# A change to a kernel

A Trainium2 kernel in raw Bass. Each change is traced through the code before it is run; then its result is given, and at the end why.

## The inputs

From the reference program:

~~~python
D_MODEL = 1024
BATCH = 1
SEQ = 512
DEPTH = 1
GRID_W = 64
HEAD_DIM = 64
N_HEADS_DIL = 8
N_HEADS_NA = 8
WIDTH_DIL = N_HEADS_DIL * HEAD_DIM
WIDTH_NA = N_HEADS_NA * HEAD_DIM
DIL_PATTERNS = ((128, 1), (512, 4), (2048, 16))
QUERY_BLOCK = 64
NA_ROWS_MAX = 8
NA_COLS = 16
T5_BUCKETS = 32
T5_MAX_DISTANCE = 1024
D_FF = 2816
CONV_WIDTH = 3
RMS_EPS = 1e-6
IN_SPLITS = (WIDTH_DIL, WIDTH_DIL, WIDTH_DIL, WIDTH_NA, WIDTH_NA, WIDTH_NA, D_MODEL, D_MODEL)
IN_COLS = sum(IN_SPLITS)
DEPTH_2 = 2
CTX_LEN = 256
N_BRANCH = 3
BRANCH_W = 1024
Q_BLOCK = 128
EPS = 1e-6
ROPE_BASE = 10000.0
NEG_INF = -1e30
MLA_HEADS = 8
MLA_NOPE = 64
MLA_ROPE = 32
MLA_V = 128
MLA_Q_RANK = 384
MLA_KV_RANK = 256
DIFF_HEADS = 8
DIFF_HD = 64
DIFF_V = 2 * DIFF_HD
SWA_HEADS = 16
SWA_KV_HEADS = 4
SWA_GROUP = SWA_HEADS // SWA_KV_HEADS
SWA_HD = 64
WINDOW = 128
D_IN = sum(IN_SPLITS_2)
_drawn_inputs = setup_inputs
def setup_inputs(seed=0):
    out = dict(first_inputs(seed))
    for name, value in second_inputs(seed + 1).items():
        if name != "x":
            out[name + "_2"] = value
    return out
def setup_inputs(seed=0):
    import zlib
    import numpy as np
    out = dict(_drawn_inputs(seed))
    spreads = {}
    factors = {'g_mix': 8.0,
     'g_ffn': 3.898,
     'conv_b': 8.0,
     'g_final': 2.714,
     'b_mod_2': 5.188,
     'norm_g_2': 5.635,
     'mla_q_norm_2': 8.0,
     'mla_kv_norm_2': 8.0,
     'diff_lq1_2': 2.911,
     'diff_lk1_2': 8.0,
     'diff_lk2_2': 6.283,
     'diff_subln_2': 8.0,
     'swa_sink_2': 8.0,
     'final_norm_2': 2.865}
    for name, (base, spread) in spreads.items():
        noise = np.random.default_rng([zlib.crc32(name.encode()), seed]).standard_normal(out[name].shape)
        drawn = base * np.exp(spread * noise) if base else spread * noise
        out[name] = __import__('jax').numpy.asarray(drawn.astype(out[name].dtype))
    for name, factor in factors.items():
        out[name] = (out[name] * factor).astype(out[name].dtype)
    return out
~~~

## The kernel

This version passes the check below. Parts that the changes do not touch are left out, as marked.

~~~python
import math
from contextlib import ExitStack
import numpy as np
import concourse.bass as bass
from concourse import mybir
F32 = mybir.dt.float32
F32R = mybir.dt.float32r
ACT = mybir.ActivationFunctionType
ALU = mybir.AluOpType
AXX = mybir.AxisListType.X
D = 1024
NK = D // 128
LAT = 512
CTX = 256
TOK = LAT + CTX
# ... lines 16 to 21 left out
C_SQ, C_SK, C_SV = 3744, 4768, 5024
# ... lines 23 to 70 left out
class Stage:
    def __init__(self, kind, **kw):
        self.kind = kind
        self.p = kw
        self.base = {}
    def __getitem__(self, key):
        return self.p.get(key)
    def at(self, base):
        self.base = dict(base)
# ... lines 80 to 85 left out
def plan():
# ... lines 87 to 93 left out
        cq = l == 0
# ... lines 95 to 102 left out
        swa = Stage("units", name="swa", n=8, nh=2, nn=0, subs=1, items=2 * ni, chunks=nc, unroll=1, **com)
# ... lines 104 to 108 left out
    def add(s, **kw):
        for k, v in kw.items():
            now[k] = now.get(k, 0) + v
    keys = ("h n square added square_mm rstd scaled high low_row lat_sq lat_ss lat_rs lat_ri lat_sp lat_n rinv spread fin down_ev x_t mm_ev rope_in rope_mm roped q_mm k_mm k_out q_out kv_ev kv_low vt_in vt_mm v_ev z_ev tanh swap_q swap_k z_scaled scores maxed exped normed "
# ... lines 113 to 118 left out
    for i, s in enumerate(st):
        s.base = dict(now)
# ... lines 121 to 132 left out
        elif k == "units":
# ... lines 134 to 137 left out
            add(s, h=n * s["nh"], n=n * s["nn"], scores=n * subs * s["items"], maxed=n * subs * s["items"],
                exped=n * subs * s["items"], normed=n * subs * (1 if s["name"] in SCALED_LAST else s["items"]), rl_mm=n * (s["name"] in SCALED_LAST), transposed=n * subs * s["chunks"] * (2 if s["name"] in TWIN else 1),
                pt_act=n * evacs(s), pt_dve=n * evacs(s), o_done=n * subs, y=n * subs)
            add(s, rope_in=n, qk_low=n, **({} if s["first"] else dict(qk_high=n)))
            if s["name"] in ("dil", "na"):
                add(s, vt_in=n, vt_mm=n, v_ev=n, bias=n * (16 if s["name"] == "dil" else 64), mod_copy=n * s["nn"], mod_sum=n * s["nn"])
            if s["name"] == "mla":
# ... lines 145 to 150 stand in the diff
            add(s, h=16 * s["subs"], tanh=8 * s["subs"], merged=8 * s["subs"], y_low=8, y_high=8, y_round=4)
        elif k == "out":
# ... lines 153 to 160 left out
            s.p["h_end"] = now["h"] + 22
            add(s, h=22, f_high=10, f_low=10, down_ev=8)
# ... lines 163 to 169 stand in the diff
    rounds = n // unroll
    if rounds > 1:
# ... lines 172 to 180 left out
def program(nc, w, out, scratch_t5, scratch_na, rows_t5, rows_na):
    stages, totals = plan()
    ctx = ExitStack()
    with ctx:
        def sb(name, shape, dt=F32):
            return ctx.enter_context(nc.sbuf_tensor(name, shape, dt))
        XT = sb("xT", [128, NK, LAT])
        HR = sb("h_high", [128, NK, TOK], F32R)
        HL = sb("h_low", [128, NK, TOK], F32R)
        lay = ExitStack()
        YH = lay.enter_context(nc.sbuf_tensor("y_high", [128, NK, TOK], F32R))
        YL = lay.enter_context(nc.sbuf_tensor("y_low", [128, NK, TOK], F32R))
        lay.close()
        YM = sb("y_and_merged", [128, 24 * TOK])
        Y = YM[:, 0:NK * TOK].rearrange("p (k t) -> p k t", k=NK)
# ... lines 196 to 202 left out
        Q = sb("qT", [128, TOK])
        KB = YM[:, 8 * TOK:12 * TOK].rearrange("p (a t) -> p a t", a=4)
        QH = sb("q_high", [128, TOK], F32R)
        QL = sb("q_low", [128, TOK], F32R)
        KH = sb("k_high", [128, TOK], F32R)
        KL = sb("k_low", [128, TOK], F32R)
# ... lines 209 to 214 stand in the diff
        ident = sb("ident", [128, 128])
        ones = sb("ones", [128, 128])
        TAB = {k: sb(k, list(w["const_" + k].shape)) for k in
               ("colmask", "cos_hd", "sin_hd", "cos_mla", "sin_mla", "rot_hd", "rot_mla")}
# ... lines 219 to 239 left out
        PS = ctx.enter_context(nc.psum_tensor("ps", [128, 4096], F32))
        def bank(b, n=512, lo=0):
            return PS[:, 512 * b + lo:512 * b + lo + n]
# ... lines 243 to 263 left out
        def sem(name):
            return ctx.enter_context(nc.semaphore(name))
        S = {k: sem("s_" + k) for k in totals if k not in ("h", "n")}
# ... lines 267 to 270 left out
        s_h = sem("s_split_done")
# ... lines 272 to 290 left out
        win2 = [w["w_in_2"][l].rearrange("(k p) m -> p k m", p=128) for l in range(2)]
# ... lines 292 to 302 left out
        def cnt(s, key, t, per, off):
            return t * per + (s.base[key] + off)
# ... lines 305 to 311 left out
        def load_split(sp, s, t, per, off, parts):
            if not isinstance(t, int) or s.base["h"] + t * per + off >= 2:
                sp.wait_ge(s_low, cnt(s, "h", t, per, off - 1))
            k = slot(s, "h", off) if not isinstance(t, int) else (s.base["h"] + t * per + off) % 2
            for dst, src in parts:
                sp.dma_start(WRAW[:, k, dst[0], dst[1]], src).then_inc(s_raw[k], 16)
        def cols(wv, c0, n=128, at=0):
            return [((slice(4 * a, 4 * a + 4), slice(at, at + n)), wv[:, 4 * a:4 * a + 4, bass.ds(c0, n)]) for a in (1, 0)]
# ... lines 320 to 328 left out
        def sp_setup(sp, s):
            def rows(dst0, tile, src):
# ... lines 331 to 377 left out
        def sp_swap(sp, s, t, per, off):
# ... lines 379 to 385 left out
            sp.wait_ge(S["rope_in"], cnt(s, "rope_in", t, per, off + 1))
# ... lines 387 to 390 left out
        def sp_stage(sp, s):
# ... lines 392 to 394 left out
            elif k == "units":
# ... lines 396 to 430 left out
                elif name == "diff":
                    def body(t, u, i):
                        for j, c in enumerate((C_DQ, C_DK, C_DV, C_Z + 1024)):
# ... lines 434 to 439 stand in the diff
                        load_split(sp, s, t, 2, 3, cols(win2[l], i * 128 + (C_Z + 2048 + 128)))
                        sp_swap(sp, s, t, 1, 1)
                    load_split(sp, s, 0, 2, 1, cols(win2[l], C_Z + 2048))
# ... lines 443 to 476 left out
            elif k == "down":
                for b in range(22):
                    hf, kb = b % 2, b // 2
                    load_split(sp, s, 0, 0, b, [((slice(4 * a, 4 * a + 4), slice(0, 128)),
                                                 wdown[:, 2 * kb + a, hf * 512:hf * 512 + 512].rearrange("p (m d) -> p m d", d=128)) for a in range(2)])
            elif k == "pre":
                for j in range(5):
# ... lines 484 to 490 stand in the diff
        def act_high(act, s, t, per, off, nk=NK):
            k = raw_slot(s, t, per, off)
            g = s.base["h"] + off + (t * per if isinstance(t, int) else 2)
            if s["h_end"] is not None and isinstance(t, int) and g >= s["h_end"]:
                return
            act.wait_ge(s_raw[k], half(s, "h", t, per, off) * 32 + 32)
            if g >= 2:
                act.wait_ge(s_h, cnt(s, "h", t, per, off - 1))
            act.activation(WR[:, k, 0:nk], WRAW[:, k, 0:nk], ACT.Copy).then_inc(s_high, 1)
        def dve_low(dve, s, t, per, off, nk=NK):
            k = raw_slot(s, t, per, off)
            g = s.base["h"] + off + (t * per if isinstance(t, int) else 2)
            if s["h_end"] is not None and isinstance(t, int) and g >= s["h_end"]:
                return
            dve.wait_ge(s_high, cnt(s, "h", t, per, off + 1))
            nc.vector.tensor_tensor(WL[:, k, 0:nk], WRAW[:, k, 0:nk], WR[:, k, 0:nk].bitcast(F32), ALU.subtract).then_inc(s_low, 1)
        def mm(*a, **kw):
            return nc.tensor.matmul(*a, **kw)
        def split_steps(pe, s, t, per, off, m, groups, high=HR, low=HL, k0=0, nk=NK, ready=None, since=0):
            k = raw_slot(s, t, per, off)
            pe.wait_ge(s_low, cnt(s, "h", t, per, off + 1))
            last = None
            for lo, n, ps in groups:
                for kc in range(nk):
                    if ready is not None and lo == 0:
                        pe.wait_ge(S[ready], s.base[ready] - since + k0 + kc + 1)
                    trio = [(WR[:, k, kc, 0:m], high[:, k0 + kc, lo:lo + n]), (WR[:, k, kc, 0:m], low[:, k0 + kc, lo:lo + n]),
                            (WL[:, k, kc, 0:m], high[:, k0 + kc, lo:lo + n])]
                    for j, (a, b) in enumerate(trio):
                        last = mm(ps, a, b, start=kc == 0 and j == 0, stop=kc == nk - 1 and j == 2)
                    if kc < nk - 1 or lo != groups[-1][0]:
                        yield
            last.then_inc(s_h, 1)
            yield
        def pe_split(*a, **kw):
            for _ in split_steps(*a, **kw):
                pass
        def pe_rows_two(pe, s, per, pairs, ready):
# ... lines 529 to 538 left out
            for kc in range(NK):
                pe.wait_ge(S[ready], s.base[ready] - 8 + kc + 1)
# ... lines 541 to 563 left out
        def mod_block(pe, s, t, per, off, c, b, at=0):
# ... lines 565 to 567 left out
        def act_mod(act, s, t, per, off, b, at=0):
# ... lines 569 to 576 left out
        def tgroups(b, ctxq, m=128):
            g = [(0, LAT, PS[0:m, 512 * b:512 * b + 512])]
            if ctxq:
                g.append((LAT, CTX, PS[0:m, 512 * b + 512:512 * b + 768]))
            return g
# ... lines 582 to 588 left out
        def items_of(s, i, sub):
# ... lines 590 to 614 left out
            rows = {"mla": [slice(0, 96)], "diff": [slice(0, 64), slice(64, 128)]}[name]
# ... lines 616 to 630 left out
        def chunks_of(s, i, sub):
# ... lines 632 to 638 left out
            if name == "swa":
                for c in (4, 5, 0, 1, 2, 3):
                    qts = [0, 1, 2, 3] if c >= 4 else [q for q in (c - 1, c, c + 1) if 0 <= q < 4]
                    pair = []
# ... lines 643 to 661 left out
            for c in range(4):
                tiles = [P4[:, q, 128 * c:128 * c + 128] for q in range(4)]
                res.append((tiles, v(c), PS[r, 5 * 512:6 * 512], False, c == 3))
            if cq:
                for c in range(2):
                    res.append(([PC[:, qt, 128 * c:128 * c + 128] for qt in range(2)], v(4 + c), PS[r, 7 * 512:7 * 512 + 256], c == 0, c == 1))
            assert len(res) == s["chunks"]
# ... lines 669 to 674 stand in the diff
                return min(max(n_side - TAIL, 0) * (group + 1) // (groups - 1), max(n_side - TAIL, 0))
            return max(n_side - TAIL, 0) * (group + 1) // groups
        def pe_scores(pe, s, t, u, i, sub, side, n_side):
            per, n = s["unroll"] * s["subs"], s["items"]
            size = 2 if paired(s) else 1
            if s["name"] == "swa":
                if i:
                    pe.wait_ge(S["z_scaled"], cnt(s, "z_scaled", t, per, u))
                else:
                    pe.wait_ge(S["y"], s.base["y"])
            else:
                pe.wait_ge(S["y"], cnt(s, "y", t, per, u * s["subs"] + sub))
            its = items_of(s, i, sub)
            for group in range(n // size):
                o = (u * s["subs"] + sub) * n + group * size
                if group * size >= 2:
                    freed = s["first"] or "mask" in its[group * size - 1]
                    key = "maxed" if freed else "exped"
                    pe.wait_ge(S[key], cnt(s, key, t, per * n, o - 2 + size))
                here = [(its[group * size + e], 2048 + 1024 * ((group * size + e) % 2)) for e in range(size)]
                mms = here[0][0]["mms"]
                for g, (lo, nn, k0) in enumerate(mms):
                    for e, (qx, kx) in enumerate(TERMS):
                        for it, b in here:
                            r = it["rows"]
                            last = mm(PS[:, b + lo:b + lo + nn], qx[r, it["q"]:it["q"] + 128], kx[r, k0:k0 + nn], start=e == 0,
                                      stop=e == 2, skip_group_check=True)
                            if e == 2 and g == len(mms) - 1:
                                last.then_inc(S["scores"], 1)
                few(side, done_by(s, n_side, group) - (done_by(s, n_side, group - 1) if group else 0))
            for _ in side:
                pass
        def act_exps(act, s, t, u, i, sub, splits, after=lambda idx: None):
            n, per = s["items"], s["unroll"] * s["subs"] * s["items"]
            for idx, it in enumerate(items_of(s, i, sub)):
                o = (u * s["subs"] + sub) * n + idx
                for at, args in splits:
                    if at == idx:
                        act_high(act, *args)
                act.wait_ge(S["maxed"], cnt(s, "maxed", t, per, o + 1))
                b = 2048 + 1024 * (idx % 2)
                src = it["dst"] if s["first"] or "mask" in it else PS[:, b + it["lo"]:b + it["hi"]]
                if s["name"] == "swa" and idx == n - 1:
                    for j in range(2):
                        h = 2 * i + j
                        act.activation(SE[:, j:n:2], NM[:, j:n:2], ACT.Exp, bias=SK[:, s["l"], h:h + 1])
                act.activation(it["dst"], src, ACT.Exp, bias=NM[:, idx:idx + 1], accum_out=SL[:, idx:idx + 1]).then_inc(S["exped"], 1)
                after(idx)
        def dve_softmax(dve, s, t, u, i, sub, splits, after=lambda idx: None):
# ... lines 724 to 812 left out
        def pe_values(pe, s, t, u, i, sub, beside=lambda: None, side=iter(()), first=0, n_side=1):
# ... lines 814 to 821 left out
            def product(c):
                tiles, v, o, start, stop = chs[c]
                key = "pt_act" if c % 2 == act_parity(s) else "pt_dve"
# ... lines 825 to 890 left out
        def evac_twin(eng, s, t, u, i, j, after=lambda c: None):
# ... lines 892 to 903 left out
        def evac_pt(eng, s, t, u, i, sub, which, after=None):
# ... lines 905 to 916 left out
        def evac_cols(s, b, dst, cq, rows=slice(0, 128)):
            res = [(dst[rows, 0:LAT], PS[rows, 512 * b:512 * b + 512])]
            if cq:
                res.append((dst[rows, LAT:TOK], PS[rows, 512 * b + 512:512 * b + 768]))
            return res
# ... lines 922 to 1013 left out
                pe_split(pe, s, t, 2, u, 128, tgroups(2, s["cq"]))
            elif name == "diff":
                pe.wait_ge(S["rope_in"], cnt(s, "rope_in", t, ui, u + 1))
                pe_split(pe, s, t, 4, 3, 128, tgroups(2, s["cq"]))
# ... lines 1018 to 1053 left out
        def act_qk_high(act, s, t, u, i):
# ... lines 1055 to 1061 left out
            rows = slice(0, 96) if name == "mla" else slice(0, 128)
# ... lines 1063 to 1068 left out
        def dve_qk_low(dve, s, t, u, i):
# ... lines 1070 to 1078 left out
            rows = slice(0, 96) if name == "mla" else slice(0, 128)
# ... lines 1080 to 1151 left out
            nc.vector.tensor_copy(VB[:, 0:nt, 0:128], PS[:, 0:128 * nt].rearrange("p (a d) -> p a d", d=128)).then_inc(S["v_ev"], 1)
# ... lines 1153 to 1179 left out
        def dve_output(dve, s, t, u, i, sub):
# ... lines 1181 to 1202 left out
            if name == "diff":
# ... lines 1204 to 1206 left out
                v.drain()
# ... lines 1208 to 1210 left out
                v.drain()
# ... lines 1212 to 1216 left out
            v.drain()
# ... lines 1218 to 1251 left out
        def moved(s):
            m = Stage(s.kind, **s.p)
            m.base = dict(s.base)
            for key, per in (("h", s["nh"]), ("n", s["nn"]), ("v_ev", 1), ("vt_in", 1), ("vt_mm", 1), ("z_ev", 1), ("q_out", 1), ("q_mm", 1), ("rope_in", 1), ("tanh", 1), ("kv_ev", 1), ("kv_low", 1),
# ... lines 1256 to 1261 stand in the diff
                return []
            if name == "swa":
                return [(0, (s, t, 2, 2))]
            return [(0, (nxt, t, s["nh"], 1)), (side_plan(s)[1], (nxt, t, s["nh"], 2))]
        def pe_units(pe, s):
            name = s["name"]
            nxt = moved(s)
# ... lines 1269 to 1278 left out
            def swa_z(t, u, i):
                if i > 0:
                    pe.wait_ge(S["z_ev"], cnt(s, "z_ev", t, 1, u))
                else:
                    pe.wait_ge(S["v_turned"], s.base["v_turned"])
                yield from split_steps(pe, s, t, 2, 1, 128, tgroups(2, s["cq"]))
# ... lines 1285 to 1290 stand in the diff
            def mla_z(t, u, i):
                pe.wait_ge(S["kv_low"], cnt(s, "kv_low", t, 2, u + 1))
                yield from split_steps(pe, s, t, 2, u, 128, tgroups(2, s["cq"]))
            def mla_side(t, u, i):
                yield from mla_z(t, u, i)
                yield from qk_steps(pe, nxt, t, u, i + 1, True)
            def z_taken(t, u):
                pe.wait_ge(S["z_ev"], cnt(s, "z_ev", t, 1, u + 1))
# ... lines 1299 to 1317 left out
            def step(t, u, i):
# ... lines 1319 to 1338 left out
                values = v_steps(pe, nx, nt, nu, ni)
# ... lines 1340 to 1355 left out
            def epilogue(t, u, i):
                wait_q(t, u)
                if name == "swa":
# ... lines 1359 to 1364 stand in the diff
                    for _ in late_mods(i, (0,)):
                        pass
# ... lines 1367 to 1369 left out
                    mod_flush(s["nn"] * s["n"] - 1)
# ... lines 1371 to 1393 left out
        def act_units(act, s):
            name = s["name"]
            nxt = moved(s)
# ... lines 1397 to 1423 left out
            def step(t, u, i):
# ... lines 1425 to 1460 left out
                if s["first"]:
                    for e in range(3, s["nn"]):
                        act_mod(act, s, i, s["nn"], e, 1, 384)
# ... lines 1464 to 1470 stand in the diff
                    act_proj_z(act, s, t, u, i)
                    evac_twin(act, s, t, u, i, 0)
                    return
                if s["first"]:
                    act_mod(act, s, i, s["nn"], 0, 1, 384)
                    evac_twin(act, s, t, u, i, 0, beside(i))
                else:
                    evac_pt(act, s, t, u, i, 0, act_parity(s))
                if s["first"]:
# ... lines 1480 to 1486 stand in the diff
                epilogue(7, 0, 7)
            else:
                units(act, s, prologue, step, epilogue)
        def dve_bias(dve, s, i):
# ... lines 1491 to 1493 left out
            if s["name"] == "na":
# ... lines 1495 to 1497 left out
                nc.vector.drain()
        def dve_units(dve, s):
            name = s["name"]
            nxt = moved(s)
# ... lines 1502 to 1516 left out
            def step(t, u, i):
# ... lines 1518 to 1538 left out
                if name == "diff":
                    dve_proj_v(dve, nxt, t, u, i + 1)
                dve_output(dve, s, t, u, i, 0)
                if name != "diff":
                    dve_proj_v(dve, nx, nt, nu, ni)
                if name != "mla":
# ... lines 1545 to 1551 stand in the diff
                    dve_proj_z(dve, s, t, u, i)
                    evac_twin(dve, s, t, u, i, 1)
# ... lines 1554 to 1566 left out
            if name == "na":
# ... lines 1568 to 1570 left out
                nc.vector.drain()
# ... lines 1572 to 1625 left out
            for tt in range(tiles_of(s["ctx"])):
# ... lines 1627 to 1634 left out
        def act_norm(act, s):
            nk = s["nk"]
# ... lines 1637 to 1652 left out
            nt = tiles_of(s["ctx"])
# ... lines 1654 to 1663 left out
        def dve_norm(dve, s):
# ... lines 1665 to 1677 left out
            nt = tiles_of(s["ctx"])
# ... lines 1679 to 1685 left out
            def low(kc):
# ... lines 1687 to 1708 left out
            return tiles_of(g == 1 or s["cq"])
# ... lines 1710 to 1757 left out
        def dve_sum_low(dve, s, kc):
            nn = TOK if s["ctx"] else LAT
            dve.wait_ge(S["m_high"], s.base["m_high"] + kc + 1)
            nc.vector.tensor_tensor(HL[:, kc, 0:nn], M[:, kc, 0:nn], HR[:, kc, 0:nn].bitcast(F32), ALU.subtract).then_inc(S["m_low"], 1)
        def pe_stage(pe, s):
            k, l = s.kind, s["l"]
            if k == "setup":
# ... lines 1765 to 1773 left out
                for kc in range(NK):
                    if kc >= 4:
                        pe.wait_ge(S["mm_ev"], kc - 3)
# ... lines 1777 to 1797 left out
            elif k == "merge":
                subs = s["subs"]
                nk = 4 if subs == 2 else 8
                def body(t, u, i):
                    for j in range(subs):
                        off = u * subs + j
                        gb = j if subs == 2 else 0
                        if s.base["tanh"] + off > 0 or not isinstance(t, int):
                            pe.wait_ge(S["tanh"], cnt(s, "tanh", t, 2, off if subs == 2 else u))
# ... lines 1807 to 1822 stand in the diff
            elif k == "out":
                if s["ctx"]:
# ... lines 1825 to 1831 left out
                    pe_split(pe, s, t, 2, u, 128, tgroups(2 * u, s["ctx"]), ready="m_low" if isinstance(i, int) and i == 0 else None)
# ... lines 1833 to 1855 left out
            elif k == "down":
                for b in range(22):
# ... lines 1858 to 1873 left out
                    last.then_inc(s_h, 1)
            elif k == "pre":
                pe_rows_two(pe, s, 0, (tgroups(0, s["cq"]), tgroups(2, s["cq"])), "low_row")
                for j in range(2, 6):
                    pe.wait_ge(S["mm_ev"], s.base["mm_ev"] + 8 + j - 1)
                    m = 96 if j == 5 else 128
                    pe_split(pe, s, 0, 0, j, m, tgroups(2 * (j % 2), s["cq"] or j >= 3, m))
# ... lines 1881 to 1883 left out
                        pe_latent_spread(pe, s, 0, s.base["lat_ri"])
                pe.wait_ge(S["mm_ev"], s.base["mm_ev"] + 8 + 6)
# ... lines 1886 to 1908 stand in the diff
            elif k == "store":
                for kc in range(8):
                    a, hf = kc // 2, kc % 2
# ... lines 1912 to 1917 stand in the diff
            k, l = s.kind, s["l"]
            if k == "setup":
# ... lines 1920 to 1922 left out
                act.activation(CS[:, 0, :, 0], VT[:, V_C:V_C + 8], ACT.Tanh, scale=0.5)
                act.activation(CS[:, 1, :, 0], VT[:, V_C2:V_C2 + 8], ACT.Tanh, scale=0.5)
                act.activation(CS[:, 1, :, 1], VT[:, V_CC:V_CC + 8], ACT.Tanh, scale=0.5).then_inc(s_cs, 1)
                act.wait_ge(s_lam, 1)
                act.activation(LT[:, :], LT[:, :], ACT.Exp).then_inc(s_ref, 1)
            elif k == "mod":
                for g in range(4):
# ... lines 1930 to 1933 left out
                    act.activation(MPS[:, g % 2, :], bank(4 + g), ACT.Copy).then_inc(S["mod_copy"], 1)
# ... lines 1935 to 1938 left out
            elif k == "merge":
                subs = s["subs"]
                nn = TOK if s["ctx"] else LAT
                if s["r"] == 2 and s["ctx"]:
                    act_rows(act)
                def y_round(kc):
                    act.activation(YT[kc % 4][:, 0:nn], Y[:, kc, 0:nn], ACT.Copy).then_inc(S["y_round"], 1)
                def y_rows(rows):
                    for kc in rows:
                        act.wait_ge(S["y_low"], s.base["y_low"] + kc + 1)
                        act.activation(YH[:, kc, 0:nn], YT[kc % 4][:, 0:nn].bitcast(F32), ACT.Copy).then_inc(S["y_high"], 1)
                        if kc % 2 == 1 and kc + 2 < NK:
                            y_round(kc + 2)
                def first_gate(j):
                    act.wait_ge(s_h, s.base["h"] + j + 1)
# ... lines 1954 to 1989 left out
            elif k == "out":
                nn = TOK if s["ctx"] else LAT
# ... lines 1992 to 2012 left out
            elif k == "down":
                def f_split(kb):
                    if kb >= 6:
                        act.wait_ge(s_h, s.base["h"] + 2 * (kb - 6) + 2)
                    act.activation(f_high(kb), F[:, 2 * kb:2 * kb + 2, :], ACT.Copy).then_inc(S["f_high"], 1)
                act_high(act, s, 0, 0, 1)
                for kb in range(11):
                    if kb < 10:
                        f_split(kb + 1)
                    if kb == 1:
                        act_rows(act)
                        for place, key in ((MB[:, 0:128], "before"), (MB[:, 256:384], "after"), (MLAST[:, 0:128], "before")):
                            act.dma_start(place, w["const_" + key]).then_inc(s_mask, 16)
# ... lines 2026 to 2043 left out
            elif k == "pre":
                for j in range(6):
                    if j:
                        act_high(act, s, 0, 0, j + 1)
                        act_square(act, s, j - 1)
                    if j == 4:
# ... lines 2050 to 2068 stand in the diff
                            VT[:, bias:bias + m1 - m0].unsqueeze(2).to_broadcast([128, m1 - m0, 2]), ALU.add)
        def norm_scale(v, a, m0, c, g):
            v.scalar_tensor_tensor(out=AC[:, a, :], in0=MOD[:, m0:m0 + 8, c], scalar=1.0, in1=VT[:, g:g + 8], op0=ALU.add, op1=ALU.mult)
        def dve_stage(dve, s):
            k, l = s.kind, s["l"]
            v = nc.vector
            if k == "setup":
# ... lines 2076 to 2081 left out
                v.tensor_copy(VT[:, :], PS[:, 0:356]).then_inc(s_vecs, 1)
# ... lines 2083 to 2085 left out
                v.drain()
                v.tensor_scalar(CS[:, :, :, :], CS[:, :, :, :], 0.5, None, ALU.mult)
                v.drain().then_inc(s_cs, 1)
                dve.wait_ge(s_t5v, 1)
                v.tensor_copy(T5V[0:8, :], PS[0:8, 512:1536]).then_inc(s_t5v, 1)
# ... lines 2091 to 2094 left out
                v.drain()
# ... lines 2096 to 2098 left out
                v.drain().then_inc(s_lam, 1)
# ... lines 2100 to 2104 left out
                for ll in range(2):
                    li = 0.8 - 0.6 * math.exp(-0.3 * ll)
                    v.tensor_tensor(NLAM[:, ll:ll + 1], LT[:, 2 * ll + 1:2 * ll + 2], LT[:, 2 * ll:2 * ll + 1], ALU.subtract)
                    v.drain()
                    v.tensor_scalar(NLAM[:, ll:ll + 1], NLAM[:, ll:ll + 1], -li, None, ALU.add)
                for kc in range(NK):
                    dve.wait_ge(S["x_t"], kc + 1)
                    v.tensor_copy(XT[:, kc, :], bank(4 + kc % 4)).then_inc(S["mm_ev"], 1)
                v.drain().then_inc(S["y"], 1)
            elif k == "mod":
                dve.wait_ge(S["mod_sum"], s.base["mod_sum"] + 4)
                modulation(v, 0, 16, PS[:, 0:32], V_BADA)
                v.drain()
# ... lines 2118 to 2122 left out
            elif k == "merge":
                subs = s["subs"]
                nn = TOK if s["ctx"] else LAT
                def y_split(kc):
                    if kc % 2 == 1:
                        dve.wait_ge(S["y_round"], s.base["y_round"] + kc // 2 + 1)
                    else:
                        if kc >= 4:
# ... lines 2131 to 2137 stand in the diff
                    v.drain()
                    if fresh:
                        v.tensor_scalar(dst, SQ[:, k, 0:nn], 0.5, None, ALU.mult).then_inc(S["merged"], 1)
                    else:
                        v.scalar_tensor_tensor(out=dst, in0=SQ[:, k, 0:nn], scalar=0.5, in1=dst, op0=ALU.mult, op1=ALU.add).then_inc(S["merged"], 1)
                    v.drain()
                def first_pair():
# ... lines 2145 to 2150 left out
                    for j in range(2):
                        dve.wait_ge(S["tanh"], s.base["tanh"] + j + 1)
                        dve.wait_ge(s_h, s.base["h"] + 3 + j)
# ... lines 2154 to 2156 left out
                def body(t, u, i):
                    for j in range(subs):
# ... lines 2159 to 2170 left out
                        dve.wait_ge(s_h, cnt(s, "h", t, 4, 2 * off + 2))
# ... lines 2172 to 2175 left out
            elif k == "out":
                g0 = 16 if l is None else 64 + 24 * l
                nn = TOK if s["ctx"] else LAT
                dve_sum_low(dve, s, NK - 1)
                if s["ctx"]:
                    dve_rows(dve, s)
                    v.drain()
                def body(t, u, i):
                    dve_low(dve, s, t, 2, u + 1)
                    dve.wait_ge(s_h, cnt(s, "h", t, 2, u + 1))
                    for lo, n, ps in tgroups(2 * u, s["ctx"]):
# ... lines 2187 to 2196 left out
            elif k == "up":
# ... lines 2198 to 2233 left out
                v.drain()
                for a, (m0, c, g) in enumerate(((56, 0, V_NG), (56, 1, V_NG), (80, 0, V_NG + 8), (80, 1, V_NG + 8))):
                    norm_scale(v, a + 2, m0, c, g)
            elif k == "down":
                def f_split(kb):
                    if kb >= 6:
                        dve.wait_ge(s_h, s.base["h"] + 2 * (kb - 6) + 2)
                    dve.wait_ge(S["f_high"], s.base["f_high"] + kb)
                    v.tensor_tensor(f_low(kb), F[:, 2 * kb:2 * kb + 2, :], f_high(kb).bitcast(F32), ALU.subtract).then_inc(S["f_low"], 1)
# ... lines 2243 to 2252 left out
                for hf in range(2):
                    dve.wait_ge(s_h, s.base["h"] + 21 + hf)
# ... lines 2255 to 2258 left out
                    if hf == 0:
                        v.drain()
                        for kc in range(1, 4):
                            dve_add(dve, s, kc, False)
            elif k == "pre":
                for j in range(6):
                    if j:
                        dve_low(dve, s, 0, 0, j + 1)
                    dve.wait_ge(s_h, s.base["h"] + j + 1)
                    rows = slice(0, 96) if j == 5 else slice(0, 128)
# ... lines 2269 to 2271 left out
                    last.then_inc(S["mm_ev"], 1)
# ... lines 2273 to 2276 left out
                v.drain()
                dve_rope(dve, s, 0, 0, 1, Q[0:96, 0:LAT], 96, 2, TAB["cos_mla"][:, :], TAB["sin_mla"][:, :],
                         PP[0:96, 4608:4608 + LAT], "roped")
                v.tensor_copy(KH[64:96, :], Q[64:96, :])
                v.drain()
                v.tensor_tensor(KL[64:96, :], Q[64:96, :], KH[64:96, :].bitcast(F32), ALU.subtract)
# ... lines 2283 to 2314 stand in the diff
                    dve.wait_ge(S["vt_mm"], s.base["vt_mm"] + e + 1)
                    b = 1024 - 1024 * e
                    v.tensor_copy(VB[:, :, 128 * e:128 * e + 128], PS[:, b:b + TOK].rearrange("p (a d) -> p a d", d=128)).then_inc(S["v_turned"], 1)
# ... lines 2318 to 2333 left out
        def fence(eng, me, s):
            eng.drain().then_inc(s_fence[me], 1)
# ... lines 2336 to 2382 left out
def kernel(**inputs):
# ... lines 2384 to 2393 left out
    for key, a in arrays.items():
        w[key[3:]] = nc.dram_tensor(key, a.shape, _mybir.dt.from_np(a.dtype), kind="ExternalInput").ap()
# ... lines 2396 to 2403 left out
~~~

## The check

Each version is built for the chip and then run in the instruction-level simulator with its race detector on. The run must end, and the outputs must be finite and agree with the reference within bounds. A version can fail by a data race, a semaphore race, a deadlock, NaN or inf, wrong values, a read of memory that it has not written, or a refusal by the build. The simulator fills memory that was never written with NaN and refuses most reads of bytes that still belong to an earlier tile.

## Change 1, to the kernel above

~~~diff
--- before.py
+++ after.py
@@ -145,6 +145,7 @@
                 add(s, q_mm=n, q_out=n, kv_ev=n, kv_low=n, v_ev=n, z_ev=n, tanh=n, swap_q=32 * n, roped=n)
             if s["name"] == "diff":
                 add(s, vt_in=n, vt_mm=n, v_ev=n, z_ev=n, tanh=n, swap_q=64 * n, swap_k=64 * n, roped=2 * n, q_out=n, o_sq=n, o_ss=n, o_rs=n)
+                add(s, h=2, k_out=2)
             if s["name"] == "swa":
                 add(s, z_ev=n, tanh=n, swap_q=64 * n, roped=n, z_scaled=n)
         elif k == "merge":
@@ -163,7 +164,7 @@
         elif k == "pre":
             add(s, h=6, mm_ev=6, rope_mm=1, roped=1, lat_sq=5, lat_ss=2, lat_rs=2, lat_ri=2, lat_sp=2, lat_n=2)
         elif k == "swapre":
-            add(s, h=5, mm_ev=4, k_out=2, rope_mm=4, k_roped=4, vt_mm=2, v_turned=2)
+            add(s, h=3, mm_ev=2, rope_mm=4, k_roped=4, vt_mm=2, v_turned=2)
     totals = dict(now)
     return st, totals
 def repeat(eng, n, unroll, body):
@@ -209,6 +210,9 @@
         BT = YM[:, 16 * TOK:16 * TOK + 2 * 896].rearrange("p (h c) -> p h c", h=2)
         VB = sb("v", [128, 6, 256])
         Z = YM[:, 12 * TOK:13 * TOK]
+        lay = ExitStack()
+        PR = lay.enter_context(nc.sbuf_tensor("probs_rounded", [128, 5120], F32R))
+        lay.close()
         PP = sb("probs", [128, 5120])
         PT = sb("probsT", [128, 2, LAT])
         VT = sb("vectors", [128, 356])
@@ -434,6 +438,8 @@
                             load_split(sp, s, t, 4, j, cols(win2[l], i * 128 + c))
                         sp_swap(sp, s, t, 1, 0)
                     repeat(sp, 8, 1, body)
+                    for j in range(2):
+                        load_split(sp, s, 8, 4, j, cols(win2[l], C_SK + 128 * j))
                 else:
                     def body(t, u, i):
                         load_split(sp, s, t, 2, 2, cols(win2[l], i * 128 + (C_SQ + 128)))
@@ -484,7 +490,7 @@
                     load_split(sp, s, 0, 0, j, cols(win2[l], 128 * j))
                 load_split(sp, s, 0, 0, 5, cols(win2[l], C_KR - 64, 96))
             elif k == "swapre":
-                for j, c in enumerate((C_SK, C_SK + 128, C_SQ, C_SV, C_SV + 128)):
+                for j, c in enumerate((C_SQ, C_SV, C_SV + 128)):
                     load_split(sp, s, 0, 0, j, cols(win2[l], c))
         def raw_slot(s, t, per, off):
             return (s.base["h"] + t * per + off) % 2 if isinstance(t, int) else slot(s, "h", off)
@@ -669,6 +675,7 @@
             return res
         TAIL = 4
         TERMS = ((QH, KH), (QH, KL), (QL, KH))
+        KEY_STEPS = 32
         def done_by(s, n_side, group):
             groups = s["items"] // (2 if paired(s) else 1)
             if s["name"] == "mla":
@@ -1256,6 +1263,14 @@
                              ("qk_high", 1), ("qk_low", 1), ("roped", 2 if s["name"] == "diff" else 1), ("swap_q", 32 if s["name"] == "mla" else 64), ("swap_k", 64), ("y", s["subs"])):
                 m.base[key] += per
             return m
+        def keys_done(s):
+            return 2 * (min(g for g in range(s["items"] // 2) if done_by(s, KEY_STEPS, g) >= KEY_STEPS // 2) + 1)
+        def act_keys(act, s, t, j, halves):
+            act.wait_ge(s_h, cnt(s, "h", t, 4, j + 1))
+            for o in halves:
+                for e in range(2):
+                    last = act.activation(KB[64 * e:64 * e + 64, 2 * j + o, :], PS[64 * o:64 * o + 64, 1024 * j:1024 * j + TOK], ACT.Copy)
+            return last
         def splits(s, nxt, t, u, sub):
             name = s["name"]
             if name == "mla":
@@ -1285,6 +1300,11 @@
             def swa_side(t, u, i):
                 yield from swa_z(t, u, i)
                 yield from qk_steps(pe, nxt, t, u, i + 1, True)
+            def key_steps(t, u):
+                pe.wait_ge(S["v_ev"], cnt(nxt, "v_ev", t, 1, u))
+                yield from split_steps(pe, nxt, t, 4, 0, 128, tgroups(0, True))
+                pe.wait_ge(S["z_ev"], cnt(nxt, "z_ev", t, 1, u))
+                yield from split_steps(pe, nxt, t, 4, 1, 128, tgroups(2, True))
             def qkv_steps(t, u, i):
                 yield from qk_steps(pe, nxt, t, u, i + 1, True)
                 yield from v_steps(pe, nxt, t, u, i + 1)
@@ -1359,6 +1379,8 @@
                     pe_scores(pe, s, t, u, i, 0, swa_z(t, u, i), nz)
                 elif name == "mla":
                     pe_scores(pe, s, t, u, i, 0, mla_z(t, u, i), nz)
+                elif name == "diff":
+                    pe_scores(pe, s, t, u, i, 0, key_steps(t, u), KEY_STEPS)
                 else:
                     pe_scores(pe, s, t, u, i, 0, iter(()), 0)
                 if s["first"]:
@@ -1464,7 +1486,11 @@
                 if name != "mla":
                     act_proj_z(act, nx, nt, nu, ni)
             def epilogue(t, u, i):
-                act_exps(act, s, t, u, i, 0, splits(s, nxt, t, u, 0) if name == "swa" else [])
+                def keys(idx):
+                    if name == "diff" and idx == keys_done(s) - 1:
+                        act_keys(act, nxt, t, 0, (0, 1)).then_inc(S["k_out"], 1)
+                ahead = [(0, (nxt, t, 4, 1)), (keys_done(s), (nxt, t, 4, 2))] if name == "diff" else splits(s, nxt, t, u, 0) if name == "swa" else []
+                act_exps(act, s, t, u, i, 0, ahead, keys)
                 if name == "mla":
                     act_proj_z(act, s, t, u, i)
                 if name == "swa":
@@ -1480,7 +1506,9 @@
                     for e in range(3, s["nn"]):
                         act_mod(act, s, i, s["nn"], e, 1, 384)
                 if name == "diff":
+                    act_keys(act, nxt, t, 1, (0,))
                     act_osq(act, s, t, u, i)
+                    act_keys(act, nxt, t, 1, (1,)).then_inc(S["k_out"], 1)
             if name == "swa":
                 for i in range(7):
                     step(i, 0, i)
@@ -1545,7 +1573,8 @@
                     dve_proj_z(dve, nx, nt, nu, ni)
             def epilogue(t, u, i):
                 dve_bias(dve, s, i)
-                dve_softmax(dve, s, t, u, i, 0, splits(s, nxt, t, u, 0) if name == "swa" else [])
+                ahead = [(0, (nxt, t, 4, 1)), (keys_done(s), (nxt, t, 4, 2))] if name == "diff" else splits(s, nxt, t, u, 0) if name == "swa" else []
+                dve_softmax(dve, s, t, u, i, 0, ahead)
                 if name == "mla":
                     dve_proj_z(dve, s, t, u, i)
                 if name == "swa":
@@ -1807,16 +1836,20 @@
                         pe_split(pe, s, t, 4, 2 * off, 128, tgroups(gb, s["ctx"]))
                         if s.base["merged"] + off > 0:
                             pe.wait_ge(S["merged"], cnt(s, "merged", t, 2, off))
-                        pe_split(pe, s, t, 4, 2 * off + 1, 128, tgroups(2 + gb, s["ctx"]), high=YH, low=YL, k0=4 * gb, nk=nk,
+                        pe_split(pe, s, t, 4, 2 * off + 1, 128, tgroups(2 + gb, s["ctx"]), high=YH, low=LowRows(s), k0=4 * gb, nk=nk,
                                  ready="y_high" if isinstance(i, int) and i == 0 else None)
                 if subs == 2:
                     body(0, 0, 0)
                 else:
+                    if s["r"] == 1:
+                        pe.wait_ge(S["k_out"], s.base["k_out"] - 1)
                     pe_split(pe, s, 0, 4, 0, 128, tgroups(0, s["ctx"]))
                     pe.wait_ge(S["y"], s.base["y"])
                     pe_split(pe, s, 0, 4, 1, 128, tgroups(4, s["ctx"]))
-                    pe_split(pe, s, 0, 4, 2, 128, tgroups(2, s["ctx"]), high=YH, low=YL, ready="y_high")
-                    pe_split(pe, s, 0, 4, 3, 128, tgroups(6, s["ctx"]), high=YH, low=YL)
+                    if s["r"] == 1:
+                        pe.wait_ge(S["k_out"], s.base["k_out"])
+                    pe_split(pe, s, 0, 4, 2, 128, tgroups(2, s["ctx"]), high=YH, low=LowRows(s), ready="y_high")
+                    pe_split(pe, s, 0, 4, 3, 128, tgroups(6, s["ctx"]), high=YH, low=LowRows(s))
                 with pe.Fori(1, 8 // (2 // subs)) as t:
                     for u in range(2 // subs):
                         body(t, u, t * (2 // subs) + u)
@@ -1886,23 +1919,16 @@
                 mm(bank(2)[0:96, :], TAB["rot_mla"][:, :], Q[0:96, 0:LAT], start=True, stop=True).then_inc(S["rope_mm"], 1)
                 pe_latent(pe, s, 1)
             elif k == "swapre":
-                def keys_turned(pair):
-                    pe.wait_ge(S["mm_ev"], s.base["mm_ev"] + 8 + pair + 1)
-                    pe.wait_ge(S["k_out"], s.base["k_out"] + pair + 1)
-                    for g in (2 * pair, 2 * pair + 1):
-                        mm(bank(4 + g), TAB["rot_hd"][:, :], KB[:, g, 0:LAT], start=True, stop=True).then_inc(S["rope_mm"], 1)
+                for g in range(4):
+                    mm(bank(4 + g), TAB["rot_hd"][:, :], KB[:, g, 0:LAT], start=True, stop=True).then_inc(S["rope_mm"], 1)
                 pe.wait_ge(S["tanh"], s.base["tanh"])
-                pe_split(pe, s, 0, 0, 0, 128, tgroups(0, True))
+                pe_split(pe, s, 0, 0, 0, 128, tgroups(0, s["cq"]))
                 pe.wait_ge(S["merged"], s.base["merged"])
                 pe_split(pe, s, 0, 0, 1, 128, tgroups(2, True))
-                keys_turned(0)
-                pe_split(pe, s, 0, 0, 2, 128, tgroups(0, s["cq"]))
-                keys_turned(1)
-                pe_split(pe, s, 0, 0, 3, 128, tgroups(2, True))
                 pe.wait_ge(S["rope_in"], s["follower"].base["rope_in"] + 1)
-                pe_split(pe, s, 0, 0, 4, 128, tgroups(0, True))
+                pe_split(pe, s, 0, 0, 2, 128, tgroups(0, True))
                 for e in range(2):
-                    pe.wait_ge(S["mm_ev"], s.base["mm_ev"] + 8 + 3 + e)
+                    pe.wait_ge(S["mm_ev"], s.base["mm_ev"] + 8 + 1 + e)
                     for tt in range(6):
                         last = nc.tensor.transpose(bank(2 - 2 * e, 128, 128 * tt), PP[:, TOK * e + 128 * tt:TOK * e + 128 * tt + 128], ident[:, :])
                     last.then_inc(S["vt_mm"], 1)
@@ -1912,6 +1938,14 @@
                     for e in range(4):
                         last = nc.tensor.transpose(bank(kc, 128, 128 * e), XT[:, 4 * hf + e, 128 * a:128 * a + 128], ident[:, :])
                     last.then_inc(S["x_t"], 1)
+        class LowRows:
+            def __init__(self, s):
+                self.kept = s["r"] == 1
+            def __getitem__(self, key):
+                rows, kc, columns = key
+                if self.kept and kc < 4:
+                    return PR[:, 2048 + TOK * kc:2048 + TOK * kc + TOK][rows, columns]
+                return YL[rows, kc, columns]
         YT = (QH, QL, KH, KL)
         SQ_ROWS = PP[:, 4 * TOK:4 * TOK + 2 * D].rearrange("p (a d) -> p a d", a=2)
         def act_stage(act, s):
@@ -2050,19 +2084,13 @@
                         act_latent(act, s, 0)
                 act_latent(act, s, 1)
             elif k == "swapre":
-                for j in range(5):
-                    act_high(act, s, 0, 0, j + 1)
-                    if j < 2:
-                        act.wait_ge(s_h, s.base["h"] + j + 1)
-                        b = 1024 * (j % 2)
-                        for e in range(2):
-                            last = act.activation(KB[64 * e:64 * e + 64, 2 * j, :], PS[0:64, b:b + TOK], ACT.Copy)
-                        last.then_inc(S["k_out"], 1)
-                    if j == 2:
-                        act.wait_ge(s_h, s.base["h"] + 3)
-                        for d, p in evac_cols(s, 0, Q, s["cq"]):
-                            last = act.activation(d, p, ACT.Copy, scale=0.125)
-                        last.then_inc(S["rope_in"], 1)
+                act_high(act, s, 0, 0, 1)
+                act.wait_ge(s_h, s.base["h"] + 1)
+                for d, p in evac_cols(s, 0, Q, s["cq"]):
+                    last = act.activation(d, p, ACT.Copy, scale=0.125)
+                last.then_inc(S["rope_in"], 1)
+                act_high(act, s, 0, 0, 2)
+                act_high(act, s, 0, 0, 3)
                 act_qk_high(act, s["follower"], 0, 0, 0)
         def modulation(v, m0, m1, ps, bias):
             v.tensor_tensor(MOD[:, m0:m1, :], ps.rearrange("p (m c) -> p m c", c=2),
@@ -2131,7 +2159,7 @@
                             dve.wait_ge(S["y_high"], s.base["y_high"] + kc - 3)
                         v.tensor_copy(YT[kc % 4][:, 0:nn], Y[:, kc, 0:nn])
                         v.drain()
-                    v.tensor_tensor(YL[:, kc, 0:nn], Y[:, kc, 0:nn], YT[kc % 4][:, 0:nn].bitcast(F32), ALU.subtract).then_inc(S["y_low"], 1)
+                    v.tensor_tensor(LowRows(s)[:, kc, 0:nn], Y[:, kc, 0:nn], YT[kc % 4][:, 0:nn].bitcast(F32), ALU.subtract).then_inc(S["y_low"], 1)
                 def add_gated(dst, b, k, fresh):
                     for d, p in evac_cols(s, b, SQ[:, k, :], s["ctx"]):
                         v.scalar_tensor_tensor(out=d, in0=d, scalar=1.0, in1=p, op0=ALU.add, op1=ALU.mult)
@@ -2283,32 +2311,21 @@
                 dve_latent_inverse(dve, s, 1)
                 dve_latent(dve, s, 1)
             elif k == "swapre":
-                def keys(j):
-                    dve.wait_ge(s_h, s.base["h"] + j + 1)
-                    b = 1024 * j
-                    for e in range(2):
-                        last = v.tensor_copy(KB[64 * e:64 * e + 64, 2 * j + 1, :], PS[64:128, b:b + TOK])
-                    last.then_inc(S["mm_ev"], 1)
                 def turn_keys(pair):
-                    dve.wait_ge(S["k_out"], s.base["k_out"] + pair + 1)
-                    v.drain()
                     for g in (2 * pair, 2 * pair + 1):
                         dve_rope(dve, s, g, 0, 1, KB[:, g, 0:LAT], 128, 4 + g, TAB["cos_hd"][:, :], TAB["sin_hd"][:, :],
                                  PP[:, 2 * TOK:2 * TOK + LAT], "k_roped")
                 def values(e):
-                    dve.wait_ge(s_h, s.base["h"] + 4 + e)
+                    dve.wait_ge(s_h, s.base["h"] + 2 + e)
                     b = 1024 - 1024 * e
                     v.tensor_copy(PP[:, TOK * e:TOK * e + TOK], PS[:, b:b + TOK]).then_inc(S["mm_ev"], 1)
                 dve_low(dve, s, 0, 0, 1)
-                keys(0)
+                dve.wait_ge(S["k_out"], s.base["k_out"])
+                turn_keys(0)
+                turn_keys(1)
                 dve_low(dve, s, 0, 0, 2)
-                keys(1)
+                values(0)
                 dve_low(dve, s, 0, 0, 3)
-                turn_keys(0)
-                dve_low(dve, s, 0, 0, 4)
-                turn_keys(1)
-                values(0)
-                dve_low(dve, s, 0, 0, 5)
                 dve_qk_low(dve, s["follower"], 0, 0, 0)
                 values(1)
                 for e in range(2):
~~~

### Trace

1. Hunks in order.
 - plan: `diff` adds h=2, k_out=2; `swapre` goes from h=5, mm_ev=4, k_out=2 to h=3, mm_ev=2.
 - Memory: `PR` ("probs_rounded", [128, 5120] F32R) is opened on a nested stack, closed, then `PP` [128, 5120] is allocated.
 - SP: two key weight loads move from `swapre` to the end of `diff`; `swapre` loads C_SQ, C_SV, C_SV+128.
 - New: `KEY_STEPS`, `keys_done`, `act_keys`, `key_steps`; the `diff` epilogues on PE, ACT and DVE use them.
 - merge: `LowRows(s)` replaces `YL`; waits on `k_out` for r == 1.
 - swapre on PE, ACT and DVE loses the key projections and their evacuation.

2. Counts of h. `diff` has n=8, nh=4 (indices t*4+0..3), so unit 7 ends at base+31, and the added two are base+32 and base+33. SP issues `load_split(sp, s, 8, 4, j, ...)`: base+32+j. PE uses `nxt` (base moved by nh=4) with t=7: base+4+28+0 = base+32, then +33. This agrees. ACT `(nxt, t, 4, 1)` goes to `act_high(act, s, t, per, off)`, with off 1. In the old swapre `act_high(act, s, 0, 0, j + 1)` is called for j=0, so off 0 is always split ahead by the previous stage's tail or by a body with off=nh. In the last `diff` unit, the ordinary lookahead should have split base+32 already if `h_end` permits.

3. The `h_end` gate: `if s["h_end"] is not None and isinstance(t, int) and g >= s["h_end"]: return`. The printed assignment sets h_end to `now["h"] + 22` in the down stage, the end of a layer, so it does not cut here. Split base+32 belongs to the lookahead inside unit 7, namely off 4 of t=7. The old swapre's first load sat at that same number, and its split was made there. The key loads occupy base+32, +33, and merge's first load is base+34, split by (nxt, t, 4, 2). This matches merge expecting its first split done. Then swapre's h=3 loads use bases from plan. Consistent.

4. Totals for the others. mm_ev: swapre adds 2, from `values(0)` and `values(1)`. PE waits on `base + 8 + 1 + e`: 8 is the initial XT increments not counted in plan, as the old `8 + 3 + e` had it. k_out: the old increments came from ACT per j<2; the new come from the diff epilogue, two. `diff` base k_out plus 2 equals merge r=1 `s.base["k_out"]`, provided that merge stage follows diff. The wait `base - 1` is the first key and `base` the second. In swapre `dve.wait_ge(S["k_out"], s.base["k_out"])` is both. rope_mm=4 and k_roped=4 stay.

5. Where does merge r=1 come in relation to diff? The branch order is mla, diff, swa; r=0,1,2. `act_rows` is called at merge r == 2, and diff's merge is r=1, followed by swapre. The follower is swa. The branches of the first block (dil, na) also merge; that merge has subs 2. `if subs == 2: body(0,0,0)` holds for first-layer merges with no k_out wait, but `LowRows` uses `s["r"] == 1` without looking at subs. Could a first-block merge with subs=2 have r=1? The r values are set in left-out lines. With kept true there the rows go to PR on both writer and reader, so values still agree, provided PP is free.

6. What does KB overlap? `KB = YM[:, 8*TOK:12*TOK]`. Y is 0..8*TOK, Z is 12..13, BT 16..18.3. M is in left-out lines, "y_and_merged", 24*TOK, so probably M = 16..24 TOK. YL is on the closed stack `lay`: YH and YL begin where YM begins. YH is 8*TOK, aliased to YM[0:8*TOK], YL to YM[8*TOK:16*TOK], assuming the allocator reuses those bytes. Therefore KB is YL kc 0..3, and Z lies on YL kc 4. That explains LowRows: rows kc<4 move to PR, which aliases PP at columns 2048 onward: 2048+4*768 = 5120, exactly the end. Good fit.

7. The kept rows in PR alias PP[2048:5120]. In merge r=1, does something else use PP there? `SQ_ROWS = PP[:, 4*TOK:4*TOK+2*D]` = 3072..5120, used by `act_rows` and its kin at r==2 merges with ctx or in down; not at r=1 on the printed lines. swapre writes PP[2*TOK: 2*TOK+LAT] = 1536..2048 for rope scratch and PP[0:1536] for values. Rope scratch ends at 2048 exactly, so it does not touch 2048+. The values copies stop at 1536. So layout was chosen to avoid overlap even while merge matmuls still read.

8. Can diff's own probabilities in PP still be read when DVE writes PR rows? `y_split(kc)` follows the DVE's own last output of diff. The transposes of P by PE precede the value products, and `dve_output` waits for those, so PE reads of PP are done; ACT exps precede them. This closes through o_done. Next, swa writes PP as exps after merge: DVE/ACT gated by scores, on PE after merge matmuls in program order. swa's exp at PP follows PE scores, which start after all merge matmuls, and matmuls complete in program order per the Trainium skill's TensorE page. swapre's PP writes below 2048 need no such gate.

9. Type and legality. PR is F32R; DVE writes `LowRows(s)[:, kc, 0:nn]` with key `(slice, kc, slice)`, returning `PR[:, 2048+TOK*kc : ...][rows, columns]`. Reader: `low[:, k0 + kc, lo:lo + n]`, ints as kc. In the Fori body with subs == 1, `k0=4*gb` and gb=0 are ints. The class is defined after pe_stage but in the same function scope before stages run, so the closure resolves. The F32R producer keeps the rounding rule as in YL.

10. Is KB free during the diff epilogue? act_keys writes YM[8*TOK..12*TOK] while diff's Y is 0..8*TOK and Z is 12*TOK. Previous owner: merge r=0 read YL there, long before. Diff's K lives in KH/KL, and its pre-split K may sit in KB too: K of `diff` projected could be KB[:, 0]. The rope of the last unit's keys finished before scores of unit 7 (qk_low). `act_keys` runs at idx keys_done−1 of unit 7, after `maxed`, after scores, after KH/KL formed. Closed.

11. PSUM banks: key_steps uses `tgroups(0, True)`, banks 0,1, and `tgroups(2, True)`, banks 2,3; scores use 2048 on, banks 4 to 7. Bank 0/1 holder: v of unit 7, waited by `v_ev` at nxt base+7 = base+8, all eight. Banks 2/3: Z, waited by `z_ev` base+8. After that, diff epilogue pe_values and output: o in banks 5,7 or others; transposes of P use banks possibly 0 to 3. In the diff middle step, `pe_scores` sides write banks 0 to 3 with the next unit's q, k, v, while pe_values follows; the second key's evacuation spans banks 2,3 and is issued after evac_twin on ACT, `act_keys(act, nxt, t, 1, (0,))`, so it stays through pe_values.

12. Does pe_values write banks 2 and 3 in diff? In the middle step Z is in 2/3 and is projected late: `pe_split(pe, s, t, 4, 3, 128, tgroups(2...))` waits on rope_in, showing K is taken from 2. The next unit's projections survive the values phase if the step's side holds them there, but the twin transposes' banks are in left-out lines. First key in banks 0/1 is evacuated by ACT before evac_twin, with no PE wait on k_out before pe_values shown, yet evac_twin follows act_keys on ACT. A transpose into bank 0 or 1 before that would collide; the left-out lines decide. The merge waits do cover 0/1 (`k_out - 1`) and 2/3 (`k_out`) before their reuse, which suggests the values phase leaves both alone.

13. Merge `tgroups(4)` second and `tgroups(6)`: guarded by y as before. swapre: `tanh` and `merged` waits remain before banks 0 and 2. Split off 2 into bank 0 waits `rope_in`. values(0): b=1024 is banks 2,3 with s_h +2; values(1): bank 0 with +3. PE transposes e=0 into bank 2 wait mm_ev +1; e=1 into bank 0 wait +2. Rope on banks 4 to 7: the new first instructions `mm(bank(4+g), ..., KB...)` come before `tanh` and `merged` waits.

14. Are banks 4 to 7 free there? Merge with subs 1 uses tgroups(gb=0) and tgroups(2) in the body, 0 to 3; only the prologue uses 4 to 7, for the first unit. Of these, DVE's `first_pair` reads 6 and 7 and ACT's `first_gate` reads 4 and 5; the Fori body's first `merged` wait orders PE after that. KB reading is ordered by the PE's earlier `k_out` wait. DVE turn_keys waits rope_mm within dve_rope; KB written in place after rope_mm of group g.

15. Cross-engine visibility on DVE: turn_keys dropped `v.drain()`, since KB is now written only by ACT and `k_out` is met. In `act_keys`, the increment attaches to the last of the activations, and ScalarE is FIFO. Key 1 half (0,) has no own increment, but the later one is FIFO-behind. A race detector could still object only if completion order were not honoured; the old code relied on the same pattern for two activations, and the FIFO basis covers it.

16. Copies from PS[64:128] to KB[0:64] on ACT shift partitions; both starts are 0 or 64. The old DVE did so, and ACT shifted 0 to 64. Legal on printed evidence.

17. Progress check: PE key_steps waits s_low for h+33, key 0's successor; ACT's split (nxt,4,1) at idx 0 waits the SP load, which waits s_low of base+32. Split base+34 into its slot waits s_h base+33, done on the side before group keys_done/2−1's completion. done_by ≥ 16 after that group means key 0's steps (2 groups × 8 = 16 steps) have run; the generator's 16th pull executes the final matmul, then `last.then_inc` and `yield`. Group 0 yields 8, group 1 yields 7 plus final: 16. Good. ACT waits for s_h only after maxed of that item; PE issues scores up two ahead, gated by maxed, which is DVE. DVE's `(keys_done)` low at idx keys_done waits s_high, which ACT does at the same idx before its maxed wait. No cycle, and if keys_done equalled items the split would be skipped; `done_by` makes half the steps finish before the last group.

18. Forecast: no fault is certain on the printed lines. The riskiest access is the KB write over YL and LowRows in PP; it closes by `2048 + TOK * kc` ending at 5120, clear of swapre's columns, and by the k_out waits. The remaining doubt is the left-out bank use in diff's value phase, which would show as a data race.

Verdict before the run: it passes the check (chance of passing: 73 in 100).

### Result

The version passed the check. It also gave the right result on a Trainium2 chip.

## Why change 1 passed

A near version read memory that it had not written, or went out of bounds:

~~~text
RuntimeError: Attempt to read data for sbuf tensor y_and_merged (id: 11) accessed memory that's potentially conflicting with
  - y_low (line 193, 
~~~

From that version to this one:

~~~diff
--- before.py
+++ after.py
@@ -211,4 +211,7 @@
         VB = sb("v", [128, 6, 256])
         Z = YM[:, 12 * TOK:13 * TOK]
+        lay = ExitStack()
+        PR = lay.enter_context(nc.sbuf_tensor("probs_rounded", [128, 5120], F32R))
+        lay.close()
         PP = sb("probs", [128, 5120])
         PT = sb("probsT", [128, 2, LAT])
@@ -1834,5 +1837,5 @@
                         if s.base["merged"] + off > 0:
                             pe.wait_ge(S["merged"], cnt(s, "merged", t, 2, off))
-                        pe_split(pe, s, t, 4, 2 * off + 1, 128, tgroups(2 + gb, s["ctx"]), high=YH, low=YL, k0=4 * gb, nk=nk,
+                        pe_split(pe, s, t, 4, 2 * off + 1, 128, tgroups(2 + gb, s["ctx"]), high=YH, low=LowRows(s), k0=4 * gb, nk=nk,
                                  ready="y_high" if isinstance(i, int) and i == 0 else None)
                 if subs == 2:
@@ -1846,6 +1849,6 @@
                     if s["r"] == 1:
                         pe.wait_ge(S["k_out"], s.base["k_out"])
-                    pe_split(pe, s, 0, 4, 2, 128, tgroups(2, s["ctx"]), high=YH, low=YL, ready="y_high")
-                    pe_split(pe, s, 0, 4, 3, 128, tgroups(6, s["ctx"]), high=YH, low=YL)
+                    pe_split(pe, s, 0, 4, 2, 128, tgroups(2, s["ctx"]), high=YH, low=LowRows(s), ready="y_high")
+                    pe_split(pe, s, 0, 4, 3, 128, tgroups(6, s["ctx"]), high=YH, low=LowRows(s))
                 with pe.Fori(1, 8 // (2 // subs)) as t:
                     for u in range(2 // subs):
@@ -1936,4 +1939,12 @@
                         last = nc.tensor.transpose(bank(kc, 128, 128 * e), XT[:, 4 * hf + e, 128 * a:128 * a + 128], ident[:, :])
                     last.then_inc(S["x_t"], 1)
+        class LowRows:
+            def __init__(self, s):
+                self.kept = s["r"] == 1
+            def __getitem__(self, key):
+                rows, kc, columns = key
+                if self.kept and kc < 4:
+                    return PR[:, 2048 + TOK * kc:2048 + TOK * kc + TOK][rows, columns]
+                return YL[rows, kc, columns]
         YT = (QH, QL, KH, KL)
         SQ_ROWS = PP[:, 4 * TOK:4 * TOK + 2 * D].rearrange("p (a d) -> p a d", a=2)
@@ -2149,5 +2160,5 @@
                         v.tensor_copy(YT[kc % 4][:, 0:nn], Y[:, kc, 0:nn])
                         v.drain()
-                    v.tensor_tensor(YL[:, kc, 0:nn], Y[:, kc, 0:nn], YT[kc % 4][:, 0:nn].bitcast(F32), ALU.subtract).then_inc(S["y_low"], 1)
+                    v.tensor_tensor(LowRows(s)[:, kc, 0:nn], Y[:, kc, 0:nn], YT[kc % 4][:, 0:nn].bitcast(F32), ALU.subtract).then_inc(S["y_low"], 1)
                 def add_gated(dst, b, k, fresh):
                     for d, p in evac_cols(s, b, SQ[:, k, :], s["ctx"]):
~~~

The weak place is the life of the swa keys. `act_keys` now writes `KB` in the diff epilogue, but `swapre` reads it only after the r == 1 merge.

`KB` is `YM[:, 8 * TOK:12 * TOK]`. `lay.close()` frees `YH` and `YL` before `YM` is placed. If `YM` starts where `YH` did, `YL` covers `YM` columns 8 * TOK to 16 * TOK and its rows kc 0 to 3 are exactly `KB`. The message, which sets `y_and_merged` against `y_low`, supports that layout.

In the near version the merge's low rows went to `YL`, so `y_split` overwrote the keys. The refused read is likely `swapre`'s first read of `KB`; the printed part names no instruction. The rule comes from the message and the check: most reads of bytes that belong to another tensor's later write are refused.

`return PR[:, 2048 + TOK * kc:2048 + TOK * kc + TOK][rows, columns]` keeps it right. With TOK = 768 the four rows fill columns 2048 to 5120 of the bytes shared with `PP`. `swapre`'s printed uses of `PP`, values in 0 to 1536 and rope scratch in 1536 to 2048, stay below. Rows 4 to 7 remain in `YL`, clear of `KB`. The writer and all three readers go through `LowRows(s)`, so they choose the same place.

The trace in hindsight. Step 6 decided it, with step 7 for the new home.

Step 3's "The old swapre's first load sat at that same number" is false: the r == 1 merge stands between diff and `swapre`, so base+32 was that merge's first load. Steps 11 and 12 place `evac_twin` in diff's epilogue on ACT, which is false: the printed epilogue calls it only for swa and under `s["first"]`. That branch runs `act_mod`, and `mod_copy` is counted for units only in dil and na, so diff takes `evac_pt`.

Step 14, "for the first unit", is false: the prologue issues four splits, two units, and `tgroups(4` and `tgroups(6` serve the second gate and second product; the loop's first `merged` wait is base + 2.

Step 17 has two false phrases. "key 0's successor": the `s_low` value base+33 means key 0 itself, index base+32, is split. "ACT waits for s_h only after maxed of that item": `act_high` waits `s_h` base+33 before item `keys_done`'s `maxed` wait; key 0's sixteenth step meets it.

Steps 5, 10, 11 and 12 rest partly on left-out lines or guesses; so does step 17's "gated by maxed", as the code may choose `exped`. The pass leaves no reported bank conflict in diff's value phase, step 12's doubt.

To carry over. When a producer is moved ahead of a stage, list every aliased view that stage writes over the moved bytes, and check that its writer and all its readers use the same new home.
